# Redistribution of the adaLN modulation steps across the mLSTM mixer and its output projection

A Trainium2 kernel in Tile, reviewed for correctness before it was run.

## The reference

~~~python
import jax, jax.numpy as jnp
from jax import lax
import numpy as np
D_MODEL = 1024
BATCH = 1
SEQ = 512
DEPTH = 2
N_MIXERS = 2
N_MLSTM = (DEPTH + 1) // 2
N_HGRN = DEPTH // 2
CHUNK = 64
M_HEADS = 8
M_DV = D_MODEL // M_HEADS
M_DQK = M_DV // 2
M_QK = M_HEADS * M_DQK
M_V = M_HEADS * M_DV
M_PROJ = 2 * M_QK + 2 * M_V + 2 * M_HEADS
CONV_K = 4
IGATE_CAP = 15.0
HG_EXPAND = 128
HG_HEADS = D_MODEL // HG_EXPAND
HG_DK = HG_EXPAND
HG_DV = D_MODEL // HG_HEADS
HG_PROJ = 2 * HG_HEADS * HG_DK + 2 * D_MODEL
D_FF = 2816
N_EXPERTS = 8
TOP_K = 2
D_FF_EXPERT = D_FF // 2
EPS = 1e-6
NEG = -1e30
F_FLOOR = 1e-30
kernel_name = 'hybrid_mlstm_hgrn2_adaln_moe'
def rmsnorm(x, w):
    x32 = x.astype(jnp.float32)
    y = x32 * lax.rsqrt(jnp.mean(x32 * x32, axis=-1, keepdims=True) + EPS)
    return (y * w.astype(jnp.float32)).astype(x.dtype)
def head_rmsnorm(h, w):
    nh, dh = h.shape[1], h.shape[3]
    y = h * lax.rsqrt(jnp.mean(h * h, axis=-1, keepdims=True) + EPS)
    return y * w.astype(jnp.float32).reshape(1, nh, 1, dh)
def split_heads(a, nh):
    b, s, _ = a.shape
    return a.reshape(b, s, nh, -1).transpose(0, 2, 1, 3)
def merge_heads(a):
    b, h, s, d = a.shape
    return a.transpose(0, 2, 1, 3).reshape(b, s, h * d)
def to_chunks(a):
    b, h, s = a.shape[:3]
    return jnp.moveaxis(a.reshape((b, h, s // CHUNK, CHUNK) + a.shape[3:]), 2, 0)
def from_chunks(a):
    a = jnp.moveaxis(a, 0, 2)
    b, h, nc, l = a.shape[:4]
    return a.reshape((b, h, nc * l) + a.shape[4:])
def causal_conv(x, w, b):
    ch = x.shape[-1]
    y = lax.conv_general_dilated(x, w[:, None, :].astype(x.dtype), window_strides=(1,),
                                 padding=[(w.shape[0] - 1, 0)],
                                 dimension_numbers=('NWC', 'WIO', 'NWC'),
                                 feature_group_count=ch)
    return y + b.astype(x.dtype)
def mlstm_chunkwise(q, k, v, li, f_pre):
    bsz, nh, _, dk = q.shape
    dv = v.shape[-1]
    lf = jax.nn.log_sigmoid(f_pre)
    mask = jnp.tril(jnp.ones((CHUNK, CHUNK), dtype=bool))
    def step(carry, xs):
        c_st, n_st, m_st = carry
        qc, kc, vc, lic, lfc = xs
        b = jnp.cumsum(lfc, axis=-1)
        d = jnp.where(mask, b[..., :, None] - b[..., None, :] + lic[..., None, :], NEG)
        inter = b + m_st[..., None]
        m_t = jnp.maximum(inter, jnp.max(d, axis=-1))
        w_inter = jnp.exp(inter - m_t)
        s = jnp.einsum('bhtd,bhsd->bhts', qc, kc) * jnp.exp(d - m_t[..., None])
        num = (w_inter[..., None] * jnp.einsum('bhtd,bhdv->bhtv', qc, c_st)
               + jnp.einsum('bhts,bhsv->bhtv', s, vc))
        den = w_inter * jnp.einsum('bhtd,bhd->bht', qc, n_st) + jnp.sum(s, axis=-1)
        h = num / jnp.maximum(jnp.abs(den), jnp.exp(-m_t))[..., None]
        b_last = b[..., -1]
        dl = b_last[..., None] - b + lic
        m_new = jnp.maximum(b_last + m_st, jnp.max(dl, axis=-1))
        wk = jnp.exp(dl - m_new[..., None])
        decay = jnp.exp(b_last + m_st - m_new)
        c_new = decay[..., None, None] * c_st + jnp.einsum('bhs,bhsd,bhsv->bhdv', wk, kc, vc)
        n_new = decay[..., None] * n_st + jnp.einsum('bhs,bhsd->bhd', wk, kc)
        return (c_new, n_new, m_new), h
    init = (jnp.zeros((bsz, nh, dk, dv), jnp.float32),
            jnp.zeros((bsz, nh, dk), jnp.float32),
            jnp.zeros((bsz, nh), jnp.float32))
    _, hs = lax.scan(step, init, (to_chunks(q), to_chunks(k), to_chunks(v), to_chunks(li), to_chunks(lf)))
    return from_chunks(hs)
def hgrn2_chunkwise(q, k, log_f, v):
    bsz, nh, _, dk = q.shape
    dv = v.shape[-1]
    mask = jnp.tril(jnp.ones((CHUNK, CHUNK), dtype=bool))
    def step(s_st, xs):
        qc, kc, gc, vc = xs
        bc = jnp.cumsum(gc, axis=2)
        diff = bc[:, :, :, None, :] - bc[:, :, None, :, :]
        decay = jnp.exp(jnp.where(mask[:, :, None], diff, NEG))
        a = jnp.einsum('bhtd,bhsd,bhtsd->bhts', qc, kc, decay)
        o = (jnp.einsum('bhtd,bhdv->bhtv', qc * jnp.exp(bc), s_st)
             + jnp.einsum('bhts,bhsv->bhtv', a, vc))
        b_last = bc[:, :, -1]
        s_new = (jnp.exp(b_last)[..., None] * s_st
                 + jnp.einsum('bhsd,bhsv->bhdv', kc * jnp.exp(b_last[:, :, None] - bc), vc))
        return s_new, o
    init = jnp.zeros((bsz, nh, dk, dv), jnp.float32)
    _, os_ = lax.scan(step, init, (to_chunks(q), to_chunks(k), to_chunks(log_f), to_chunks(v)))
    return from_chunks(os_)
def mlstm_mixer(h, w_in, i_bias, f_bias, conv_w, conv_b, norm_w, w_out):
    proj = h @ w_in
    qk = jax.nn.silu(causal_conv(proj[..., :2 * M_QK], conv_w, conv_b))
    q = split_heads(qk[..., :M_QK], M_HEADS).astype(jnp.float32)
    k = split_heads(qk[..., M_QK:], M_HEADS).astype(jnp.float32) * (M_DQK ** -0.5)
    v = split_heads(proj[..., 2 * M_QK:2 * M_QK + M_V], M_HEADS).astype(jnp.float32)
    o = proj[..., 2 * M_QK + M_V:2 * M_QK + 2 * M_V]
    gates = proj[..., 2 * M_QK + 2 * M_V:].astype(jnp.float32)
    i_pre = gates[..., :M_HEADS] + i_bias.astype(jnp.float32)
    i_pre = IGATE_CAP * jnp.tanh(i_pre / IGATE_CAP)
    f_pre = gates[..., M_HEADS:] + f_bias.astype(jnp.float32)
    hh = mlstm_chunkwise(q, k, v, jnp.swapaxes(i_pre, 1, 2), jnp.swapaxes(f_pre, 1, 2))
    hh = merge_heads(head_rmsnorm(hh, norm_w)).astype(h.dtype) * jax.nn.sigmoid(o)
    return hh @ w_out
def hgrn2_mixer(h, w_in, lb, norm_w, w_out):
    proj = h @ w_in
    fd = HG_HEADS * HG_DK
    q = jax.nn.silu(proj[..., :fd]).astype(jnp.float32)
    f = proj[..., fd:2 * fd].astype(jnp.float32)
    i = proj[..., 2 * fd:2 * fd + D_MODEL].astype(jnp.float32)
    g = proj[..., 2 * fd + D_MODEL:]
    lb = lb.astype(jnp.float32)
    f_t = lb + (1.0 - lb) * jax.nn.sigmoid(f)
    log_f = jnp.log(jnp.maximum(f_t, F_FLOOR))
    k = (1.0 - lb) * jax.nn.sigmoid(-f)
    o = hgrn2_chunkwise(split_heads(q, HG_HEADS), split_heads(k, HG_HEADS),
                        split_heads(log_f, HG_HEADS), split_heads(i, HG_HEADS))
    o = merge_heads(head_rmsnorm(o, norm_w)).astype(h.dtype) * jax.nn.silu(g)
    return o @ w_out
def swiglu(t, wg, wu, wd):
    return (jax.nn.silu(t @ wg) * (t @ wu)) @ wd
def moe_swiglu(h, router_w, wg, wu, wd):
    bsz, s, d = h.shape
    t = h.reshape(bsz * s, d)
    logits = (t @ router_w).astype(jnp.float32)
    top_logits, top_idx = lax.top_k(logits, TOP_K)
    top_w = jax.nn.softmax(top_logits, axis=-1)
    gates = jnp.einsum('tk,tke->te', top_w, jax.nn.one_hot(top_idx, N_EXPERTS, dtype=jnp.float32)).astype(h.dtype)
    y = jnp.zeros_like(t)
    for e in range(N_EXPERTS):
        y = y + gates[:, e:e + 1] * swiglu(t, wg[e], wu[e], wd[e])
    return y.reshape(bsz, s, d)
def setup_inputs(seed: int = 0) -> dict:
    key = jax.random.key(seed)
    ks = iter(jax.random.split(key, 32))
    def nrm(shape, scale):
        return jax.random.normal(next(ks), shape, jnp.float32) * scale
    d = D_MODEL
    return {
        'x': nrm((BATCH, SEQ, d), 1.0),
        'c': nrm((BATCH, d), 1.0),
        'ada_w': nrm((DEPTH, d, 6 * d), 0.5 * d ** -0.5),
        'ada_b': nrm((DEPTH, 6 * d), 0.02),
        'norm1_w': 1.0 + nrm((DEPTH, d), 0.02),
        'norm2_w': 1.0 + nrm((DEPTH, d), 0.02),
        'final_norm_w': 1.0 + nrm((d,), 0.02),
        'm_w_in': nrm((N_MLSTM, d, M_PROJ), d ** -0.5),
        'm_i_bias': nrm((N_MLSTM, M_HEADS), 0.1),
        'm_f_bias': jnp.linspace(3.0, 6.0, M_HEADS, dtype=jnp.float32)[None, :] + nrm((N_MLSTM, M_HEADS), 0.1),
        'm_conv_w': nrm((N_MLSTM, CONV_K, 2 * M_QK), CONV_K ** -0.5),
        'm_conv_b': nrm((N_MLSTM, 2 * M_QK), 0.01),
        'm_norm_w': 1.0 + nrm((N_MLSTM, M_V), 0.02),
        'm_w_out': nrm((N_MLSTM, M_V, d), M_V ** -0.5),
        'h_w_in': nrm((N_HGRN, d, HG_PROJ), d ** -0.5),
        'h_lb_logits': nrm((N_HGRN, HG_HEADS * HG_DK), 0.5),
        'h_norm_w': 1.0 + nrm((N_HGRN, d), 0.02),
        'h_w_out': nrm((N_HGRN, d, d), d ** -0.5),
        'ffn_w_gate': nrm((N_MLSTM, d, D_FF), d ** -0.5),
        'ffn_w_up': nrm((N_MLSTM, d, D_FF), d ** -0.5),
        'ffn_w_down': nrm((N_MLSTM, D_FF, d), D_FF ** -0.5),
        'moe_router': nrm((N_HGRN, d, N_EXPERTS), d ** -0.5),
        'moe_w_gate': nrm((N_HGRN, N_EXPERTS, d, D_FF_EXPERT), d ** -0.5),
        'moe_w_up': nrm((N_HGRN, N_EXPERTS, d, D_FF_EXPERT), d ** -0.5),
        'moe_w_down': nrm((N_HGRN, N_EXPERTS, D_FF_EXPERT, d), D_FF_EXPERT ** -0.5),
    }
def reference(x, c, ada_w, ada_b, norm1_w, norm2_w, final_norm_w,
              m_w_in, m_i_bias, m_f_bias, m_conv_w, m_conv_b, m_norm_w, m_w_out,
              h_w_in, h_lb_logits, h_norm_w, h_w_out,
              ffn_w_gate, ffn_w_up, ffn_w_down,
              moe_router, moe_w_gate, moe_w_up, moe_w_down):
    cond = jax.nn.silu(c)
    gam = jax.nn.softmax(h_lb_logits.astype(jnp.float32), axis=0)
    lower_bounds = jnp.cumsum(gam, axis=0) - gam[:1]
    for layer in range(DEPTH):
        j = layer // N_MIXERS
        mod = (cond @ ada_w[layer] + ada_b[layer])[:, None, :]
        shift1, scale1, gate1, shift2, scale2, gate2 = jnp.split(mod, 6, axis=-1)
        hn = rmsnorm(x, norm1_w[layer]) * (1 + scale1) + shift1
        if layer % N_MIXERS == 0:
            y = mlstm_mixer(hn, m_w_in[j], m_i_bias[j], m_f_bias[j], m_conv_w[j], m_conv_b[j],
                            m_norm_w[j], m_w_out[j])
        else:
            y = hgrn2_mixer(hn, h_w_in[j], lower_bounds[j], h_norm_w[j], h_w_out[j])
        x = x + gate1 * y
        hn = rmsnorm(x, norm2_w[layer]) * (1 + scale2) + shift2
        if layer % 2 == 0:
            y = swiglu(hn, ffn_w_gate[j], ffn_w_up[j], ffn_w_down[j])
        else:
            y = moe_swiglu(hn, moe_router[j], moe_w_gate[j], moe_w_up[j], moe_w_down[j])
        x = x + gate2 * y
    return rmsnorm(x, final_norm_w)
_drawn_inputs = setup_inputs
def setup_inputs(seed=0):
    import zlib
    import numpy as np
    out = dict(_drawn_inputs(seed))
    spreads = {}
    factors = {'norm1_w': 5.102,
     'norm2_w': 3.244,
     'final_norm_w': 7.651,
     'm_i_bias': 8.0,
     'm_conv_b': 63.705,
     'm_norm_w': 7.907,
     'h_norm_w': 6.263}
    for name, (base, spread) in spreads.items():
        noise = np.random.default_rng([zlib.crc32(name.encode()), seed]).standard_normal(out[name].shape)
        drawn = base * np.exp(spread * noise) if base else spread * noise
        out[name] = __import__('jax').numpy.asarray(drawn.astype(out[name].dtype))
    for name, factor in factors.items():
        out[name] = (out[name] * factor).astype(out[name].dtype)
    return out
~~~

## The kernel before

This version passed the check below.

Parts that the change does not touch are left out, as marked.

~~~python
from contextlib import ExitStack
import numpy as np
import concourse.bacc as bacc
import concourse.bass as bass
import concourse.tile as tile
from concourse import mybir
from concourse.bass_utils import run_bass_kernel_spmd
F32 = mybir.dt.float32
F32R = mybir.dt.float32r
BF16 = mybir.dt.bfloat16
I32 = mybir.dt.int32
U32 = mybir.dt.uint32
AF = mybir.ActivationFunctionType
OP = mybir.AluOpType
AX = mybir.AxisListType
PSUM = bass.MemoryType.PSUM
DRAM = bass.MemoryType.DRAM
P = 128
D = 1024
T = 512
KT = D // P
NC = T // P
H = 8
DFF = 2816
FT = DFF // P
FE = 1408
ET = FE // P
NE = 8
EPS = 1e-6
RSQRT = (1595932665.0, (0.703952253, 1.68191391), (0.5, 1.5000003))
NEG = -1e30
F_FLOOR = 1e-30
H_ORDER = ("v0", "h2", "h4", "v1", "h6", "g0", "g4")
def _plan():
# ... lines 35 to 43 left out
    out_order = [(k, f) for k in k8 for f in range(4)] + [(k, f) for k in range(4) for f in range(4, 8)] + \
        [(k, f) for f in range(4, 8) for k in range(4, 8)]
    add("m_out", [("m_w_out", k, f) for k, f in out_order])
    for s in range(2):
        f0 = s * ET
# ... lines 49 to 65 left out
PLAN, AT = _plan()
NB = len(PLAN)
MB = KT * 2 * ET + KT * ET
assert NB % 8 == 0 and MB % 8 == 0
VEC = {}
# ... lines 71 to 75 left out
NVEC = _n
CAP = 152
NSLOT = NE * CAP
NROW = NSLOT + 2 * T
NY = NSLOT - CAP
# ... lines 81 to 112 left out
CONST, CC = _consts()
EARLY = 3
# ... lines 115 to 131 left out
class Weights:
# ... lines 133 to 139 left out
    def load(self, n):
        while self.next_load < min(n, len(self.plan)):
            src, s0, cnt = self.plan[self.next_load]
            pool = self.early.get(self.next_load) or self.raw[self.next_load % len(self.raw)]
            t = pool.tile([P, 2, 1024], F32, name=f"raw{self.next_load}", tag="raw")
# ... lines 145 to 149 left out
    def want(self, slot):
        nc, left = self.nc, []
        while self.next_slot < min(slot + 1, self.n_slots, self.freed + self.bufs):
# ... lines 153 to 156 left out
            hi = self.split.tile([P, 1024], F32R, name=f"whi{s}", tag="whi")
            lo = self.split.tile([P, 1024], F32R, name=f"wlo{s}", tag="wlo")
# ... lines 159 to 214 left out
class Plan:
    TABLES = {AF.Exp: ("exp_and_others", "natural_log_exp_and_others"), AF.Ln: ("natural_log", "natural_log_exp_and_others"),
# ... lines 217 to 261 left out
def weave(plan, main, sides, lanes, slack, backlog):
# ... lines 263 to 283 left out
    def force():
        fill()
        x = min(live, key=lambda x: (x[2], x[0]))
        step(x)
    for r in main:
# ... lines 289 to 301 left out
class Kernel:
    def __init__(self, nc, tc, ctx, a, dbg):
        self.nc, self.tc, self.ctx, self.a, self.dbg = Core(nc), tc, ctx, a, dbg
        nc = self.nc
        pool = lambda name, bufs, **kw: ctx.enter_context(tc.tile_pool(name=name, bufs=bufs, **kw))
# ... lines 307 to 316 left out
    def ps(self, name, shape=(P, 512), dt=F32):
        return self.pp.tile(list(shape), dt, name=name, tag="ps")
    def slot(self, name, shape=(P, 512), dt=F32):
        return self.big.tile(list(shape), dt, name=name, tag="big")
    def C(self, name, g="c"):
        return self.cst[g][:, CC[g, name]]
    def consts(self, g, pool, **kw):
        src = self.a["const_" + g]
        self.cst[g] = pool.tile([P, src.shape[1]], F32, name=f"cst_{g}", **kw)
# ... lines 326 to 329 left out
    def rsqrt(self, v, pool, name):
        V = self.nc.vector
        y, a = (pool.tile(list(v.shape), F32, name=f"{name}{i}", tag=f"{name}{i}") for i in "ya")
# ... lines 333 to 366 left out
    def setup(self):
        nc, a = self.nc, self.a
        c = self.const
        self.cond = self.adp.tile([P, D], F32, name="cond")
        nc.sync.dma_start(self.cond, self.a["c"].to_broadcast([P, D]))
        self.vec = c.tile([P, NVEC], F32, name="vec")
        nc.gpsimd.dma_start(self.vec, a["vec"])
        self.x = []
        for k in range(KT):
            t = self.xp.tile([P, T], F32, name=f"x{k}", tag="x")
# ... lines 377 to 380 left out
        self.one = c.tile([P, 1], F32, name="one")
        nc.vector.memset(self.one, 1.0)
        self.eps = c.tile([P, 1], F32, name="eps")
        nc.vector.memset(self.eps, EPS)
        self.mean = c.tile([P, P], F32, name="mean")
        nc.vector.memset(self.mean, 1.0 / D)
        self.mod = [c.tile([P, 6, 8], F32, name=f"mod{l}") for l in range(2)]
        self.A = [c.tile([P, 2, 8], F32, name=f"A{l}") for l in range(2)]
# ... lines 389 to 395 left out
    def ada_first(self, pool):
        nc = self.nc
        raws = {}
        AB, S = nc.scalar.activation, self.mod[0]
        b = pool.tile([P, KT], F32, name="ab", bufs=1)
        n1 = self.V("n1_0")
        nc.vector.scalar_tensor_tensor(b, self.bias(0, 1), 1.0, n1, op0=OP.add, op1=OP.mult)
        def load(d):
            if d < KT:
                raws[d] = pool.tile([P, 2, D], F32, name=f"ad{d}", tag="ad")
# ... lines 406 to 419 left out
    def ada_rest(self):
# ... lines 421 to 425 left out
        def load():
            for i in left if self.ada_room else ():
                pool = self.ada_room.pop(0)
                raws.append((pool.tile([P, D], F32, name=f"ar{i}", tag="ar", bufs=2), pool))
                nc.sync.dma_start(raws[-1][0], self.a["ada"][i])
                if not self.ada_room:
                    break
        load()
        yield
        for l, j in parts:
# ... lines 436 to 443 left out
            if j % 3 == 1:
                self.scale_of(l, j // 3)
    def ada(self, n=1):
        for _ in range(n):
            next(self.ada_g, None)
    def square(self, k):
# ... lines 450 to 452 left out
        sq = self.nrm.tile([P, T], F32, name="sq", tag="tmp" if k else "ssq", **({} if k else {"bufs": 1}))
# ... lines 454 to 460 left out
    def token_scale(self):
# ... lines 462 to 468 left out
        v = self.nrm.tile([P, NC], F32, name="ms", tag="ms", bufs=1)
        self.nc.vector.tensor_scalar(v, ps, EPS, None, op0=OP.add)
        self.rs = self.rsqrt(v, self.nrm, "rs")
    def norm(self, l, i, before=()):
# ... lines 473 to 476 left out
        rs = self.nrm.tile([P, T], F32, name="rs", tag="rs", bufs=1)
# ... lines 478 to 482 left out
        def s0(k):
            u[k] = self.nrm.tile([P, T], F32, name="u", tag="tmp")
            nc.vector.scalar_tensor_tensor(u[k], self.x[k], sc[:, k:k + 1], rs, op0=OP.mult, op1=OP.mult)
            his[k] = self.act.tile([P, T], F32R, name=f"hi{k}", tag="act")
            nc.scalar.activation(his[k], u[k], AF.Identity, bias=sh[:, k:k + 1])
        def s1(k):
            lo = self.act.tile([P, T], F32R, name=f"lo{k}", tag="act")
            nc.vector.scalar_tensor_tensor(lo, u[k], sh[:, k:k + 1], his[k].bitcast(F32), op0=OP.add, op1=OP.subtract)
            self.hn.append((his[k], lo))
        stages = [s1, s0, *before]
        n = len(stages) - 1
        for i in range(KT + n):
            for s, f in enumerate(stages):
                k = i - n + s
                if 0 <= k < KT:
                    f(k)
                    if s == 0:
                        yield k, self.hn[k]
    def resid(self, k, ps, l, j):
        self.nc.vector.scalar_tensor_tensor(self.x[k], ps, self.mod[l][:, j, k:k + 1], self.x[k],
                                            op0=OP.mult, op1=OP.add)
    def group_first(self, name, n, normed):
        accs = []
        b = AT[name]
        for k, x in normed:
            if k == 0:
                accs = [self.ps(f"{name}{j}") for j in range(n)]
            for j in range(n):
                self.mm3(accs[j], self.W.get(b), x, k == 0, k == KT - 1)
                b += 1
        return accs
    def tile_ws(self, b, xs, acc):
        n = len(xs)
        for k in range(n):
            self.mm3(acc, self.W.get(b + k), xs[k], k == 0, k == n - 1)
            if k % 2:
                yield
    def tile_tok(self, b, i, acc):
        mm = self.nc.tensor.matmul
        ts = slice(i * P, (i + 1) * P)
        for k in range(KT):
            hi, lo = self.W.get(b + 4 * k, 4, i == NC - 1)
            xh, xl = self.hn[k][0][:, ts], self.hn[k][1][:, ts]
            mm(acc, xh, hi, start=k == 0, stop=False)
            mm(acc, xh, lo, start=False, stop=False)
            mm(acc, xl, hi, start=False, stop=k == KT - 1)
            if k % 2:
                yield
    def out_proj(self, name, hh, l, side=lambda: None):
        b = AT[name]
        xs, accs = [], {}
        def mm(k, f):
            nonlocal b
            self.mm3(accs[f], self.W.get(b), xs[k], k == 0, k == KT - 1)
            b += 1
        def done(f):
            self.resid(f, accs.pop(f), l, 2)
            self.square(f)
        for f in range(4):
            accs[f] = self.ps(f"{name}{f}")
        for k in range(KT):
            x = next(hh)
            while x is None:
                yield "wait"
                x = next(hh)
            xs.append(x)
            for f in range(4):
                mm(k, f)
            yield
        for f in range(4):
            accs[4 + f] = self.ps(f"{name}{4 + f}")
            done(f)
        for k in range(4):
            for f in range(4, 8):
                mm(k, f)
        for f in range(4, 8):
            for k in range(4, KT):
                mm(k, f)
                side()
            done(f)
            yield
    def to_dmajor(self, tp, w, pool, name):
        tag = "act" if pool is self.act else "big"
        hi = pool.tile([P, T], F32R, name=f"yhi{name}", tag=tag)
        lo = pool.tile([P, T], F32R, name=f"ylo{name}", tag=tag)
        self.nc.scalar.activation(hi, tp, AF.Copy, scale=w)
        self.nc.vector.scalar_tensor_tensor(lo, tp, w, hi.bitcast(F32), op0=OP.mult, op1=OP.subtract)
        return hi, lo
    def mlstm(self):
        nc, tc = self.nc, self.tc
        V, S = nc.vector, nc.scalar
        ident = self.C("ident")
        with ExitStack() as ctx:
            one = ctx.enter_context(tc.tile_pool(name="one", bufs=1))
            self.consts("m", one)
            neg = self.C("neg", "m")
            R = one.tile([P, T], F32, name="R")
            nc.gpsimd.memset(R, 0.0)
            with tc.tile_pool(name="adf", bufs=6) as adf, tc.tile_pool(name="rawf", bufs=2) as rawf:
                self.W.early = {2: rawf, 3: rawf}
                a0 = self.ada_first(adf)
                S.activation(self.cond, self.cond, AF.Silu)
                for k in range(KT):
                    self.square(k)
                self.W.rush(2)
                accs = self.group_first("m_g0", 7, self.norm(0, 0, (a0,)))
            self.dump("hn0", [x for h in self.hn for x in h])
            self.big = ctx.enter_context(tc.tile_pool(name="big0", bufs=24))
            va_p = ctx.enter_context(tc.tile_pool(name="va", bufs=8))
            sm = ctx.enter_context(tc.tile_pool(name="sm", bufs=4))
            qk = {}
            def conv(f, ps):
                y = qk[f] = self.slot(f"qk{f}")
                cw = lambda j: self.V("cw", j * 8 + f)
                S.activation(y, ps, AF.Identity, scale=cw(3), bias=self.V("cb", f))
                for j in (1, 2, 3):
                    V.scalar_tensor_tensor(y[:, j:], ps[:, :T - j], cw(3 - j), y[:, j:], op0=OP.mult, op1=OP.add)
            def silu(f):
                S.activation(qk[f], qk[f], AF.Silu)
            g = accs[0]
            gb = self.V("gb")
            s8 = lambda name: self.slot(name)[0:8]
            ib = sm.tile([8, 1], F32, name="ib", tag="ib")
            th, li, z, az, lf, m, bc, w = (s8(n) for n in ("th", "li", "z", "az", "lf", "m", "bc", "w"))
# ... lines 607 to 612 left out
            cols = one.tile([P, NC, P], F32, name="cols")
            va, ys, og, hh, rsd, rows = {}, {}, {}, {}, {}, []
            ch = lambda t: t.rearrange("p (c t) -> p c t", t=P)
            def gates():
                S.activation(az, z, AF.Abs)
# ... lines 618 to 628 left out
                V.tensor_copy(w[:, 0:P], R[0:8, 0:P])
                V.tensor_tensor(ch(w[:, P:]), ch(R[0:8, P:]),
                                m[:, P - 1:T - P:P].unsqueeze(2).to_broadcast([8, NC - 1, P]), op=OP.add)
                V.tensor_sub(R[64:72], li, bc)
                yield
                S.activation(R[32:40], w, AF.Exp)
                S.activation(R[96:104], m, AF.Exp, scale=-1.0)
                nc.gpsimd.dma_start(self.GR[8:16], R[32:40])
                yield
                cp = self.ps("cp")
                for c in range(NC):
                    nc.tensor.transpose(cp[:, c * P:(c + 1) * P], R[:, c * P:(c + 1) * P], ident)
                yield
                V.tensor_copy(cols, cp.rearrange("p (c r) -> p c r", c=NC))
                rows.append(cols)
            todo = [(1, accs[3]), (5, accs[4]), (2, accs[5]), (6, accs[6])]
            def convs():
                for f in (0, 4):
                    silu(f)
                yield
                for n in range(3):
                    fs = [todo.pop(0) for _ in range(2)]
                    for f, ps in fs:
                        conv(f, ps)
                        yield
                    for f, _ in fs:
                        silu(f)
                    yield
            def main():
                for n, f in enumerate((3, 7)):
                    acc = self.ps(f"qk{f}")
                    yield from self.tile_ws(AT["m_qk"] + 8 * n, self.hn, acc)
                    todo.append((f, acc))
                    self.ada()
                for a in range(2):
                    for i in range(NC):
                        acc = self.ps(f"v{a}{i}")
                        yield from self.tile_tok(AT["m_v"] + 32 * a, i, acc)
                        t = va_p.tile([P, 4, P + 1], F32, name=f"va{a}{i}", tag="va")
                        S.activation(t[:, :, 0:P], acc.rearrange("p (h d) -> p h d", h=4), AF.Copy)
                        nc.gpsimd.memset(t[:, :, P:P + 1], 1.0)
                        va[a, i] = t
                        self.ada()
                for a in range(2):
                    for i in range(NC):
                        acc = self.ps(f"o{a}{i}")
                        yield from self.tile_tok(AT["m_o"] + 32 * a, i, acc)
                        t = og[a, i] = self.slot(f"og{a}{i}")
                        V.tensor_copy(t, acc)
                        self.ada(2)
                    for i in range(NC):
                        S.activation(og[a, i], og[a, i], AF.Sigmoid)
            def pair(p):
                q, k = qk[p], qk[4 + p]
                a, hl = p // 2, 2 * (p % 2)
                PT = []
                for s in range(2):
                    h = 2 * p + s
                    PT.append(self.slot(f"dt{h}"))
                    nc.gpsimd.dma_start(PT[s], self.GR[h:h + 1].to_broadcast([P, T]))
                wb = self.slot(f"wb{p}")
                for s in range(2):
                    h = 8 + 2 * p + s
                    nc.gpsimd.dma_start(wb[64 * s:64 * s + 64], self.GR[h:h + 1].to_broadcast([64, T]))
                for s in range(2):
                    nc.gpsimd.tensor_tensor(ch(PT[s]), ch(PT[s]), neg.unsqueeze(1).to_broadcast([P, NC, P]), op=OP.add)
                kp = self.ps(f"kp{p}")
                for c in range(NC):
                    nc.tensor.transpose(kp[:, c * P:(c + 1) * P], k[:, c * P:(c + 1) * P], ident)
                yield
                for s in range(2):
                    h = 2 * p + s
                    for c in range(NC):
                        S.activation(PT[s][:, c * P:(c + 1) * P], PT[s][:, c * P:(c + 1) * P], AF.Exp,
                                     bias=cols[:, c, 64 + h:65 + h])
                    yield
                kt = self.slot(f"kt{p}").rearrange("p (c s d) -> p c s d", c=NC, s=2)
                kpv = kp.rearrange("p (c s d) -> p c s d", c=NC, s=2)
                sps = [self.ps(f"S{2 * p + s}") for s in range(2)]
                for c in range(NC):
                    cs = slice(c * P, (c + 1) * P)
                    for s in range(2):
                        hs = slice(64 * s, 64 * s + 64)
                        nc.tensor.matmul(sps[s][:, cs], k[hs, cs], q[hs, cs], start=True, stop=True)
                for s in range(2):
                    wk = PT[s][:, P - 1::P].unsqueeze(2).to_broadcast([P, NC, 64])
                    V.scalar_tensor_tensor(kt[:, :, s, :], kpv[:, :, s, :], 0.125, wk, op0=OP.mult, op1=OP.mult)
                yield
                for s in range(2):
                    V.scalar_tensor_tensor(PT[s], sps[s], 0.125, PT[s], op0=OP.mult, op1=OP.mult)
                yield
                dec = sm.tile([P, NC], F32, name=f"dec{p}", tag="dec")
# ... lines 721 to 726 left out
                dn = sm.tile([P, NC, 2], F32, name=f"dn{p}", tag="dn")
                ssq = sm.tile([P, NC, 2], F32, name=f"ssqm{p}", tag="ssqm")
                def n0(c):
                    cs = slice(c * P, (c + 1) * P)
                    nu = nus[c] = self.ps(f"nu{p}{c}", (P, 2, P + 1))
                    if c < NC - 1:
                        cu = self.ps(f"cu{p}{c}", (P, P + 1))
                        new = st[c + 1] = sm.tile([P, 2, P + 1], F32, name=f"st{p}{c}", tag="st")
# ... lines 735 to 751 left out
                def n1(c):
                    nu = nus.pop(c)
                    if (a, c) not in ys:
                        ys[a, c] = self.slot(f"y{a}{c}")
                    y = ys[a, c][:, hl * P:(hl + 2) * P].rearrange("p (s d) -> p s d", s=2)
                    S.activation(y, nu[:, :, 0:P], AF.Copy)
                    V.scalar_tensor_tensor(dn[:, c], nu[:, :, P], -1.0, cols[:, c, 96 + 2 * p:98 + 2 * p],
                                           op0=OP.mult, op1=OP.max)
                    V.tensor_tensor(dn[:, c], dn[:, c], nu[:, :, P], op=OP.max)
                    sq = sm.tile([P, P], F32, name="sqm", tag="sqm", bufs=2)
                    for s in range(2):
                        S.activation(sq, y[:, s], AF.Square, accum_out=ssq[:, c, s:s + 1])
                for _ in skew(NC, n0, n1):
                    yield
                V.scalar_tensor_tensor(dn, dn, EPS, dn, op0=OP.mult, op1=OP.mult)
                V.scalar_tensor_tensor(dn, ssq, 1.0 / P, dn, op0=OP.mult, op1=OP.add)
                dn = self.rsqrt(dn, sm, "rsm")
                for s in range(2):
                    rsd[2 * p + s] = dn[:, :, s]
            def close(h):
                a, hl = h // 4, slice((h % 4) * P, (h % 4 + 1) * P)
                for c in range(NC):
                    y = ys[a, c][:, hl]
                    V.scalar_tensor_tensor(y, y, rsd[h][:, c:c + 1], og[a, c][:, hl], op0=OP.mult, op1=OP.mult)
                yield
                tp = self.ps(f"tph{h}")
                for c in range(NC):
                    nc.tensor.transpose(tp[:, c * P:(c + 1) * P], ys[a, c][:, hl], ident)
                yield
                hh[h] = self.to_dmajor(tp, self.V("mnw", h), self.big if h < 4 else self.act, f"h{h}")
            sides = [(lambda: True, gates()), (lambda: len(rows) > 0, convs())]
            sides += [(lambda p=p: 4 + p in qk and (0, 0) in va and len(rows) > 0, pair(p)) for p in range(4)]
            sides += [(lambda h=h: (h // 4, NC - 1) in og and h in rsd, close(h)) for h in range(4)]
            self.W.ahead = 4
            weave(nc.plan, main(), sides, 2, 0.0, 3.0)
            self.W.ahead = 3
            self.dump("y", [ys[a, c] for a in range(2) for c in range(NC)])
            def heads():
                todo = [close(h) for h in range(4, H)]
                for h in range(4):
                    for t in todo:
                        next(t, None)
                    yield hh[h]
                for h in range(4, H):
                    yield hh[h]
            for _ in self.out_proj("m_out", heads(), 0):
                pass
            self.dump("hh0", [x for h in range(H) for x in hh[h]])
    def ffn(self):
        nc, tc = self.nc, self.tc
        with ExitStack() as ctx:
            self.big = ctx.enter_context(tc.tile_pool(name="big1", bufs=30))
            self.ada_room += [ctx.enter_context(tc.tile_pool(name="adx", bufs=2))] * 2
            def swi(gp, up, f):
                g = self.slot(f"fg{f}")
                nc.scalar.activation(g, gp, AF.Silu)
                nc.vector.tensor_mul(g, g, up)
                hi, lo = self.slot(f"fhi{f}", dt=F32R), self.slot(f"flo{f}", dt=F32R)
                nc.scalar.activation(hi, g, AF.Copy)
                nc.vector.tensor_sub(lo, g, hi.bitcast(F32))
                return hi, lo
            def tile(b, xs, name):
                acc = self.ps(name)
                for _ in self.tile_ws(b, xs, acc):
                    pass
                return acc
            for s in range(2):
                h = []
                b = AT[f"f_in{s}"]
                if s == 0:
                    accs = self.group_first("f_in0", 4, self.norm(0, 1))
                    h = [swi(accs[0], accs[1], 0), swi(accs[2], accs[3], 1)]
                    b += 32
                while len(h) < ET:
                    f = len(h)
                    gp = tile(b, self.hn, f"fgp{s}{f}")
                    self.ada()
                    up = tile(b + 8, self.hn, f"fup{s}{f}")
                    self.ada()
                    b += 16
                    h.append(swi(gp, up, f))
                b = AT[f"f_down{s}"]
                for d in range(KT):
                    acc = tile(b + d * ET, h, f"fd{s}{d}")
                    self.resid(d, acc, 0, 5)
                    if s:
                        self.square(d)
                    self.ada()
            self.ada(100)
    def hgrn(self):
        nc, tc = self.nc, self.tc
        V, S = nc.vector, nc.scalar
        ident = self.C("ident")
        with ExitStack() as ctx:
            pool = lambda name, bufs: ctx.enter_context(tc.tile_pool(name=name, bufs=bufs))
            big, one, sm = pool("big2", 2), pool("one2", 1), pool("sm2", 4)
            new = lambda name, tag, bufs, shape=(P, 512): big.tile(list(shape), F32, name=name, tag=tag, bufs=bufs)
            self.consts("h", one)
            rm = self.C("rm", "h")
            lvm = one.tile([P, 7, 64], U32, name="lvm")
            self.consts("l", self.nrm, tag="tmp")
            V.tensor_copy(lvm, self.C("lv", "l").rearrange("p (l t) -> p l t", l=7))
            e = one.tile([P, 3, 8], F32, name="lbs")
# ... lines 855 to 861 left out
            lb, lb1 = e[:, 1], e[:, 2]
            QK, LF, Q1, v, g, hh = {}, {}, {}, {}, {}, {}
            def evac(n, qf):
                t = {}
# ... lines 866 to 891 left out
            def proj():
# ... lines 893 to 896 left out
                z = self.nrm.tile([P, T], F32, name="zero", tag="tmp")
# ... lines 898 to 929 left out
            def gated(hs):
                for h in hs:
                    S.activation(g[h], g[h], AF.Silu)
                for h in hs:
                    if h in hh:
                        V.tensor_mul(hh[h], hh[h], g[h])
                    on.add(h)
            def sel(qk, h):
                return bass.AP(tensor=qk.tensor, offset=qk.offset,
                               ap=[list(qk.ap[0]), [2 * h, T // (2 * h)], [h + T, 2], [1, h]])
            def core(h):
# ... lines 941 to 947 left out
                eb = sm.tile([P, NC], F32, name="eb", tag="eb")
# ... lines 949 to 955 left out
                A = new("A", "A", 3)
# ... lines 957 to 971 left out
                def l0(i):
# ... lines 973 to 977 left out
                    E = Es[i] = self.nrm.tile([P, T], F32, name=f"E{n}", tag="tmp")
                    b4, e4 = split(bc, n), split(E, n)
                    mid = b4[:, :, 0, n - 1:n].to_broadcast([P, T // (2 * n), n])
                    V.tensor_tensor(e4[:, :, 1], b4[:, :, 1], mid, op=OP.subtract)
                    V.tensor_tensor(e4[:, :, 0], mid, b4[:, :, 0], op=OP.subtract)
                    S.activation(E, E, AF.Exp)
                def l1_(i):
                    n = levels[i][1]
                    if n > 1:
                        M = Ms[i] = new(f"M{n}", "M", 3)
# ... lines 988 to 1016 left out
                for c in range(NC):
# ... lines 1018 to 1025 left out
                    if c < NC - 1:
                        n = sm.tile([P, P], F32, name="St", tag="St")
# ... lines 1028 to 1033 left out
                ssq = sm.tile([P, NC], F32, name="ssqh", tag="ssqh")
# ... lines 1035 to 1050 left out
                t = hh[h] = self.xp.tile([P, T], F32, name=f"hh{h}", tag="x")
# ... lines 1052 to 1055 left out
            def heads():
                for h in range(H):
                    while h not in hh or h not in on:
                        yield None
                    hi = self.act.tile([P, T], F32R, name=f"hhi{h}", tag="act")
                    lo = self.act.tile([P, T], F32R, name=f"hlo{h}", tag="act")
                    S.activation(hi, hh[h], AF.Copy)
                    V.tensor_sub(lo, hh[h], hi.bitcast(F32))
                    self.x[h] = self.xp.tile([P, T], F32, name=f"xr{h}", tag="x")
                    nc.gpsimd.dma_start(self.x[h], self.X[h])
                    yield hi, lo
            out = self.out_proj("h_out", heads(), 1, lambda: next(self.side, None))
            def main():
                yield from proj()
# ... lines 1070 to 1073 left out
            done, on = {-2, -1}, set()
            weave(nc.plan, main(), [(lambda h=h: h in LF, core(h)) for h in range(H)], 3, -0.3, 3.0)
            return out
    def router(self):
# ... lines 1078 to 1083 left out
    def pre_route(self, pool, lps, xt):
# ... lines 1085 to 1104 left out
        def evac(i, j):
            xt[i][j] = self.act.tile([P, 512], F32, name=f"xt{i}{j}", tag="act")
# ... lines 1107 to 1118 left out
        for k in range(4, KT):
# ... lines 1120 to 1122 left out
            if k == KT - 2:
                self.lgs = pool.tile([NE, T], F32, name="lgs")
# ... lines 1125 to 1133 left out
        for i in range(NC):
            for j in range(2):
                zt[i][j] = self.act.tile([P, 512], F32, name=f"zt{i}{j}", tag="act")
                nc.scalar.activation(zt[i][j], xt[i][j], AF.Copy, scale=self.rs[:, i:i + 1])
        self.zt = zt
    def route(self, pool, lps, xt):
        nc, tc = self.nc, self.tc
        V, S = nc.vector, nc.scalar
        n3 = [P, NC, NE]
        t = lambda name, dt=F32, shape=n3: pool.tile(list(shape), dt, name=name)
# ... lines 1144 to 1173 left out
        def picks(e, i, w):
            t = self.nrm.tile([P, T], F32, name=f"pick{e}{i}", tag=("tmp", "rs")[i == 3], **({"bufs": 1} if i == 3 else {}))[:, :CAP]
# ... lines 1176 to 1215 left out
        def rest(sl, ok, gate):
# ... lines 1217 to 1248 left out
            return g, r, n_over
        self.last_rows = lambda i: picks(NE - 1, i, mask[:, i, NE - 1:NE])
        return pick, rest, *spread()
    def moe(self, out, stop):
        nc, tc = self.nc, self.tc
        V, S = nc.vector, nc.scalar
        with ExitStack() as ctx:
            pool = lambda name, bufs: ctx.enter_context(tc.tile_pool(name=name, bufs=bufs))
            rp = pool("rp", 1)
            self.consts("r", rp)
            self.fw = rp.tile([P, 2, 512], F32, name="fw")
            nc.gpsimd.dma_start(self.fw.rearrange("p j c -> p (j c)"), self.a["fnw"].to_broadcast([P, D]))
            self.sel = [rp.tile([n, T], F32R, name=f"sel{n}") for n in (P, CAP - P)]
            self.bef = rp.tile([P, P], BF16, name="bef")
            nc.gpsimd.tensor_copy(self.bef, self.C("before", "r"))
            self.one_b = rp.tile([P, P], BF16, name="one_b")
            nc.gpsimd.memset(self.one_b, 1.0)
            lps = self.ps("lps", (P, NC, NE))
            xt = [[None, None] for _ in range(NC)]
            self.side = self.pre_route(rp, lps, xt)
            for _ in out:
                pass
            self.dump("x3", self.x)
            if stop == "hgrn":
                return
            for _ in self.side:
                pass
            pick, rest, *slots = self.route(rp, lps, xt)
            with ExitStack() as ctx:
                pools = [ctx.enter_context(tc.tile_pool(name=n, bufs=2)) for n in ("xe", "he", "wk", "rawm")]
                self.W.raw.append(pools.pop())
                self.W.loads = 3
                g, r, n_over = self.experts(*pools, xt, pick, lambda: rest(*slots))
            self.finish(xt, g, r)
            n = nc.values_load(n_over, min_val=0, max_val=2 * T)
# ... lines 1284 to 1286 left out
    def overflow(self, xt):
        nc, tc = self.nc, self.tc
        V, S = nc.vector, nc.scalar
# ... lines 1290 to 1292 left out
        with tc.tile_pool(name="ov", bufs=1) as op:
            hn = [op.tile([P, T], F32, name=f"ohn{k}") for k in range(KT)]
# ... lines 1295 to 1299 left out
            with tc.For_i(0, NE, 1) as e:
                gm = op.tile([P, NC], F32, name="ogm")
                nc.sync.dma_start(gm, self.GM[bass.ds(e, 1)].rearrange("e p i -> p (e i)"))
                hs = []
                for f in range(ET):
                    w = op.tile([P, 2, KT, P], F32, name=f"ow{f}", tag="ow")
# ... lines 1306 to 1311 left out
                    h = op.tile([P, T], F32, name=f"oh{f}")
# ... lines 1313 to 1315 left out
                for d in range(KT):
                    if d % 4 == 0:
                        s0 = d * ET // KT
                        w = op.tile([P, 6, KT * P], F32, name=f"owd{d}", tag="owd")
# ... lines 1320 to 1325 left out
                    y = op.tile([P, T], F32, name=f"oy{d}", tag="oy")
# ... lines 1327 to 1333 left out
    def experts(self, xp, hp, wk, xt, pick, rest):
        nc, W = self.nc, self.W
        V, S = nc.vector, nc.scalar
# ... lines 1337 to 1339 left out
        def fetch(e):
            rows[e] = [[self.xp.tile([P, T], F32, name=f"xr{q}{j}{e}", tag="x")[:HC] for j in range(2)]
# ... lines 1342 to 1346 left out
        def place(e):
            xs[e] = xp.tile([P, KT, 2, CAP], F32R, name=f"x{e}", tag="x")
        def turn(e, k0, kn):
# ... lines 1350 to 1361 left out
            def t0():
                nonlocal t
                t = wk.tile([P, 3, CAP], F32, name=f"xm{e}{k0}", tag="xm", bufs=1)[:, :kn]
# ... lines 1365 to 1375 left out
        def act(e, f, gu):
            t = hp.tile([P, 2, CAP], F32, name=f"t{e}{f}", tag="t", bufs=4)
            h = hs[e, f] = hp.tile([P, 2, CAP], F32R, name=f"h{e}{f}", tag="h", bufs=ET + EARLY + 2)
# ... lines 1379 to 1393 left out
        def down(e, d, yp):
# ... lines 1395 to 1397 left out
            if dd == 0:
                ys[e, j] = (wk.tile([P, 4 * CAP], F32, name=f"y{e}{j}", tag="y", bufs=2), self.ps(f"yp{e}{j}"),
                            self.ps(f"yq{e}{j}", (R2, 512) if final else (4 * R2, P)))
            if d == 0:
                ys[e] = [wk.tile([P, 2, 512], F32, name=f"yt0{e}", tag="yt0", bufs=1),
                         wk.tile([4 * R2, 2, P], F32, name=f"yt1{e}", tag="yt1", bufs=1)]
            (y4, *tp), yt = ys[e, j], ys[e]
            y = wk.tile([P, CAP], F32, name=f"y{e}{d}", tag="yd", bufs=2)
# ... lines 1406 to 1417 left out
            def b3():
                if final:
                    for q, n in enumerate((P, R2)):
                        hi, lo = (self.xp.tile([P, T], F32R, name=f"ly{x}{q}", tag="x")[:n] for x in "hl")
# ... lines 1422 to 1445 left out
        def add(i, j):
            for c in range(2):
                y = self.xp.tile([P, T], F32, name=f"yg{i}{j}{c}", tag="x")
                nc.gpsimd.indirect_dma_start(out=y, out_offset=None, in_=self.Y[j],
                                             in_offset=bass.IndirectOffsetOnAxis(ap=r["else"][:, c, i:i + 1], axis=0))
                W.at(3 + c, lambda y=y, c=c: V.scalar_tensor_tensor(xt[i][j], y, g["else"][:, c, i:i + 1], xt[i][j],
                                                                    op0=OP.mult, op1=OP.add))
        b = AT["moe"]
# ... lines 1454 to 1497 left out
    def finish(self, xt, g, r):
        nc, tc = self.nc, self.tc
        V, S = nc.vector, nc.scalar
        with tc.tile_pool(name="fin", bufs=4) as fp:
            ssq = fp.tile([P, 2, NC], F32, name="zs", bufs=1)
            zr = fp.tile([P, NC], F32, name="zr", bufs=1)
            o = [fp.tile([P, 2, 512], F32, name=f"o{i}", tag="o") for i in range(NC)]
            ys = [self.xp.tile([P, T], F32, name=f"yl{i}", tag="x") for i in range(NC)]
# ... lines 1506 to 1520 left out
            def f1(n):
                v = fp.tile([P, 2], F32, name=f"fv{n}", tag="fv")
# ... lines 1523 to 1527 left out
    def norm_out(self, xt):
        nc, tc = self.nc, self.tc
        with tc.tile_pool(name="fin2", bufs=2) as fp:
            for i in range(NC):
                ssq = fp.tile([P, 2], F32, name=f"os{i}", tag="os")
                v = fp.tile([P, 1], F32, name=f"ov{i}", tag="ov")
                o = fp.tile([P, 2, 512], F32, name=f"oo{i}", tag="oo")
# ... lines 1535 to 1540 left out
    def run(self, stop=None):
        tc, nc = self.tc, self.nc
        self.XG = [self.dram.tile([NROW, 512], F32, name=f"XG{j}") for j in range(2)]
        self.Y = [self.dram.tile([NY, 512], F32, name=f"Y{j}") for j in range(2)]
        self.YL = self.dram.tile([CAP, 512], F32, name="YL")
        self.X = self.dram.tile([KT, P, T], F32, name="X")
        self.GM = self.dram.tile([NE, P, NC], F32, name="GM")
        self.GR = self.dram.tile([16, T], F32, name="GR")
        self.ctx.enter_context(tc.manual_schedule())
        with tc.tile_pool(name="adp", bufs=1) as self.adp:
# ... lines 1551 to 1560 left out
        with tc.tile_pool(name="rt", bufs=1) as rt:
            self.rw, self.rwa = (rt.tile([P, KT, NE], F32, name=n) for n in ("rw", "rwa"))
            self.rwb = rt.tile([P, NE], F32, name="rwb")
            nc.gpsimd.dma_start(self.rw, self.a["router"])
            self.moe(self.hgrn(), stop)
def _pack(inp):
    f = lambda n: np.asarray(inp[n])
    m_in = f("m_w_in")[0]
    gates = np.zeros((D, P), np.float32)
# ... lines 1570 to 1577 left out
    for i, (n, k, c) in enumerate(PLAN):
        w[i // 8, :, i % 8, :] = mats[n][k * P:(k + 1) * P, c * P:(c + 1) * P]
    blk = lambda a: a.reshape(NE, a.shape[1] // P, P, a.shape[2] // P, P)
    gu = np.stack([blk(f("moe_w_gate")[0]), blk(f("moe_w_up")[0])], 1)
    gu = gu.transpose(0, 4, 1, 2, 3, 5).reshape(NE, -1, P, P)
    dn = blk(f("moe_w_down")[0]).transpose(0, 3, 1, 2, 4).reshape(NE, -1, P, P)
    moe = np.concatenate([gu, dn], 1).reshape(NE * MB // 8, 8, P, P).transpose(0, 2, 1, 3)
    col = lambda v: v.reshape(-1, P).T
    gb = np.zeros((P, 1), np.float32)
    gb[0:8, 0] = f("m_i_bias")[0]
    gb[32:40, 0] = f("m_f_bias")[0]
    vec = np.concatenate([
        col(f("ada_b")[0]), col(f("ada_b")[1]), col(f("norm1_w")[0]), col(f("norm1_w")[1]),
        col(f("norm2_w")[0]), col(f("norm2_w")[1]), col(f("m_conv_w")[0].reshape(-1)), col(f("m_conv_b")[0]),
        col(f("m_norm_w")[0]), col(f("h_lb_logits")[0]), col(f("h_norm_w")[0]), gb], 1)
    ada = f("ada_w")
    a0 = ada[0][:, 0:2048].reshape(D, 2, KT, P).transpose(2, 3, 1, 0)
    ar = np.concatenate([ada[0].reshape(D, 6, D)[:, 2:], ada[1].reshape(D, 6, D)], 1)
    ar = ar.transpose(1, 2, 0).reshape(80, P, D)
    return {
        "w": w.reshape(NB // 8, P, 1024), "moe": moe.reshape(-1, P, 1024), "vec": vec, **CONST,
        "x": f("x")[0].T.reshape(KT, P, T).transpose(1, 0, 2), "ada0": a0, "ada": ar, "c": f("c"),
        "router": f("moe_router")[0].reshape(KT, P, NE).transpose(1, 0, 2), "fnw": f("final_norm_w")[None],
    }
def _program(arrays, dbg=(), stop=None):
    nc = bacc.Bacc("TRN2", target_bir_lowering=False, num_devices=1)
    a = {n: nc.dram_tensor(f"in_{n}", v.shape, F32, kind="ExternalInput").ap() for n, v in arrays.items()}
    a["out"] = nc.dram_tensor("out_0", [T, D], F32, kind="ExternalOutput").ap()
    d = {n: nc.dram_tensor(f"dbg_{n}", [P, w], F32, kind="ExternalOutput").ap() for n, w in dbg}
# ... lines 1607 to 1616 left out
~~~

## The change

The remaining adaLN modulation columns are computed in small steps by the `ada_rest` generator, interleaved with other work so that their weight loads and dot products hide behind matmuls. This version moves twelve of the mixer's steps out of the V and O projection loops and into the output projection. Eight go before the last four heads are handed over, and four go between the second group's matmuls through a new `mid` hook on `out_proj`. The aim is to even out DMA and elementwise load while keeping every modulation vector ready before its consumer.

~~~diff
--- before.py
+++ after.py
@@ -527,9 +527,9 @@
             mm(acc, xh, lo, start=False, stop=False)
             mm(acc, xl, hi, start=False, stop=k == KT - 1)
             if k % 2:
                 yield
-    def out_proj(self, name, hh, l, side=lambda: None):
+    def out_proj(self, name, hh, l, side=lambda: None, mid=lambda: None):
         b = AT[name]
         xs, accs = [], {}
         def mm(k, f):
             nonlocal b
@@ -554,8 +554,9 @@
             done(f)
         for k in range(4):
             for f in range(4, 8):
                 mm(k, f)
+            mid()
         for f in range(4, 8):
             for k in range(4, KT):
                 mm(k, f)
                 side()
@@ -667,16 +668,18 @@
                         t = va_p.tile([P, 4, P + 1], F32, name=f"va{a}{i}", tag="va")
                         S.activation(t[:, :, 0:P], acc.rearrange("p (h d) -> p h d", h=4), AF.Copy)
                         nc.gpsimd.memset(t[:, :, P:P + 1], 1.0)
                         va[a, i] = t
-                        self.ada()
+                        if i < 2:
+                            self.ada()
                 for a in range(2):
                     for i in range(NC):
                         acc = self.ps(f"o{a}{i}")
                         yield from self.tile_tok(AT["m_o"] + 32 * a, i, acc)
                         t = og[a, i] = self.slot(f"og{a}{i}")
                         V.tensor_copy(t, acc)
-                        self.ada(2)
+                        if i < 2:
+                            self.ada(2)
                     for i in range(NC):
                         S.activation(og[a, i], og[a, i], AF.Sigmoid)
             def pair(p):
                 q, k = qk[p], qk[4 + p]
@@ -792,10 +795,11 @@
                     for t in todo:
                         next(t, None)
                     yield hh[h]
                 for h in range(4, H):
+                    self.ada(2)
                     yield hh[h]
-            for _ in self.out_proj("m_out", heads(), 0):
+            for _ in self.out_proj("m_out", heads(), 0, mid=self.ada):
                 pass
             self.dump("hh0", [x for h in range(H) for x in hh[h]])
     def ffn(self):
         nc, tc = self.nc, self.tc
~~~

## The check

The check is the build for the chip, then a run in the instruction-level simulator with its race detector on. The run must end, and the outputs must be finite and agree with the reference within bounds. The ways it can end:

A. it passes
B. a data race: two accesses to the same memory (SBUF, PSUM or DRAM) that nothing orders, a PSUM bank conflict among them
C. a semaphore race: a wait that different increments can meet, or an increment or clear that is not ordered with a wait and can change what the wait sees
D. deadlock or hang: instructions wait on each other for ever, whether the build finds the cycle, the simulator stops, or the run times out
E. NaN or inf turns up in an output or on the way
F. wrong values: finite, but they differ from the reference by more than the check allows
G. a read of memory that was never written or still holds another tile's data, or an access out of bounds
H. the build refuses the kernel: no space, an operand or instruction that the hardware rules do not allow, or a check of the builder such as low-precision accumulation
I. the chip stops the program with an error

## The review, before the run

**Step count, the main risk.** `ada_rest` is a generator, so correctness depends on how many `next` calls precede each use of `mod` or `A`.
- Before, `main` made 2 (qk) + 8 (v) + 16 (o) = 26 calls.
- Now it makes 2 + 2·2 (v, `if i < 2`) + 2·2·2 (o) = 14.
- `heads()` adds 4·2 = 8, because `out_proj` pulls all KT = 8 items and the last four each run `self.ada(2)` first. That gives 22.
- `mid` runs once per `k in range(4)`, adding 4, for 26 in total.

The generator state on entering `ffn` is therefore unchanged.

**First consumer.** `done(f)` for f 0..3 runs `self.resid(f, accs.pop(f), l, 2)`, which reads `mod[0][:, 2]`. At that point 22 calls have been made. The packed order in `ar` starts with layer 0, j = 2, so this column group takes the priming call plus 8 steps, and perhaps one more call for a tail after the last yield. That is 10 at most, so it is ready.

**Second consumer.** `self.norm(0, 1)` needs j = 3, j = 4 and `scale_of(0, 1)`. This takes 1 + 24 calls. If the scale code sits after the last yield, the 26th call runs it. There is no spare call, but the 26th call is the last `mid`, which precedes the f 4..7 `done` steps and the whole of `ffn`. The margin equals that of the passing version.

**Third consumer.** `resid(d, acc, 0, 5)` comes after 18 further calls in `f_in0`, so 44 against about 34 needed. `self.ada(100)` still drains anything left before `adx` closes.

**Raw buffers.** `load()` takes one entry of `ada_room` per tile, with tag `ar` and `bufs=2`. The visible room protocol is independent of where the calls sit. A pending prefetch already crossed from the mixer into `ffn` before this change, so the pool's lifetime already covers the new call sites. The sync queue waits on consumers emitted earlier.

**PSUM.** The `ada` array holds output channels on partitions and inputs along the free axis, against `cond` broadcast to 128 partitions. That points to free-axis dot products, with no accumulator bank. Even one bank would fit. During the `heads` calls the four `tph` tiles are already evacuated, because `close` finishes in its third `next`. During `mid` only accumulators 4..7 remain open. Interposing elementwise work does not alter any start/stop flag.

**Other `out_proj` user.** `hgrn` passes four positional arguments, so `mid` keeps its no-op default. `mid=self.ada` is a bound method with n = 1. `self` is in scope in `heads`.

**Least trusted place: `weave`.** It interleaves by the estimated plan, and removing `ada` work from `main` changes those estimates from v(0,2) onward.
- Everything up to qk7 is unchanged, so `todo` holds its last pair as before when `convs` pops it.
- `big0` has 24 slots. With pairs 2 and 3 both live: 4 qk + 8 scratch + 8 ys + 4 og = 24.
- In the closing phase: 8 ys + 8 og + 8 hh = 24.
- A main stream running further ahead of the pairs could exceed this. Less elementwise work in `main` should instead let the sides run earlier, which frees qk sooner.
- The opposite hazard is a pair reaching `va[a, c]` before `main` creates it. The start condition names only `(0, 0) in va`, and the guard, if any, is in omitted lines.

This remains the residual doubt.

**Numerics and races.** The same operations run on the same operands. Tile derives the semaphores from tile accesses, and no new memory is shared.

Chances: A 83%, B 2%, C 1%, D 6%, E 1%, F 3%, G 1%, H 3%, I 0%.

Forecast: A

## The result

The version passed the check. It also gave the right result on a Trainium2 chip.

## An earlier try

An earlier version of this change read memory that it had not written, or went out of bounds:

~~~text
RuntimeError: Attempt to read data for sbuf tensor A0_121 (id: 22) accessed memory that's uninitialized
~~~

From that version to this one:

~~~diff
--- before.py
+++ after.py
@@ -790,19 +790,19 @@
             self.W.ahead = 3
             self.dump("y", [ys[a, c] for a in range(2) for c in range(NC)])
             def heads():
                 todo = [close(h) for h in range(4, H)]
                 for h in range(4):
                     for t in todo:
                         next(t, None)
                     yield hh[h]
                 for h in range(4, H):
-                    self.ada(2 if h < 6 else 1)
+                    self.ada(2)
                     yield hh[h]
             for _ in self.out_proj("m_out", heads(), 0, mid=self.ada):
                 pass
             self.dump("hh0", [x for h in range(H) for x in hh[h]])
     def ffn(self):
         nc, tc = self.nc, self.tc
         with ExitStack() as ctx:
             self.big = ctx.enter_context(tc.tile_pool(name="big1", bufs=30))
             self.ada_room += [ctx.enter_context(tc.tile_pool(name="adx", bufs=2))] * 2
~~~

## Which parts matter

Each of these was run through the same check:

- the change without its part at lines 558 to 558 (from `for f in range(4, 8):`) of the kernel before: read memory that it had not written, or went out of bounds ("RuntimeError: Attempt to read data for sbuf tensor A0_121 (id: 22) accessed memory that's uninitialized")
- the change without its part at lines 671 to 671 (from `self.ada()`) of the kernel before: passed the check

## Why

The change moves generator steps, so what has to hold is a count. `ada_rest` advances once per `next`, and each reader of `mod` or `A` needs enough calls before it.

**The count.** In the old version `main` makes 2 calls after the two qk tiles, 8 in the V loop and 2·8 = 16 in the O loop, which is 26. The new version makes 2 + 2·2 + 2·2·2 = 14 there. `heads()` adds 4·2 = 8, because `out_proj` draws all KT = 8 heads and each of the last four runs `self.ada(2)` first. `mid()` adds one call per trip of `for k in range(4)`. The total is 26 again when `ffn` starts.

**Why 26.** `ffn` begins with `self.group_first("f_in0", 4, self.norm(0, 1))`, and no `self.ada()` in `ffn` comes before it. The norm scales by `sc`, whose definition is left out; the tile named `A0` is `self.A[0]`. Its second half comes from `self.scale_of(l, j // 3)` under `if j % 3 == 1`, so at j = 4. `_pack` lays layer 0 out from j = 2. If the generator follows that order with eight tiles per j, the call that reaches the first `yield` plus 3·8 = 24 steps make 25. A tail after the last yield would take a 26th.

**What the runs decide.** The earlier try used `self.ada(2 if h < 6 else 1)`, so `heads()` gave 6 and the total was 24. It stopped on a read of uninitialised `A0_121`. Dropping the `mid()` line leaves 14 + 8 = 22, and it stopped with the same message. This version, with 26, passes. Putting the V-loop calls back gives 30 and also passes. So 22 and 24 are too few, 26 and 30 are enough, and 25 was not run. The generator does not need exactly 26 at this point; it needs the layer-0 scale to be finished. The smallest slip shown to break the kernel is thus two missing steps, and it was made once.

**The first gate.** `done(f)` for f = 0..3 reads `mod[0][:, 2]` through `self.resid(f, accs.pop(f), l, 2)`, after the loop that draws all heads. At that point 22 calls have been made, against about 9 or 10 needed. Both failing runs named `A0`, a tile that a later consumer reads, which agrees with this column being ready.

**Later readers.** In the first half of `ffn` nine trips make two calls each. With 26 before them that is 44 when `self.resid(d, acc, 0, 5)` first runs, against about 34. `self.ada(100)` would finish anything left.

**The open accumulation groups.** `mid()` falls between matmuls into accumulators 4..7. Each comes from `self.ps`, whose default is 128 × 512 fp32, a full bank per tile by the Trainium skill's "PSUM — Partial Sum Buffer". The start and stop conditions, `k == 0` and `k == KT - 1`, do not depend on the hook. The other caller, `h_out`, passes no `mid` and gets the empty default.

**Not settled.** The bodies of `ada_rest`, `weave` and `norm` are partly left out, so the exact call that writes the scale is inferred, and the totals count the printed calls; a call in a line left out would add to each of them. That the altered load on `main` upsets neither the slots of `big0` nor the `va` reads in `pair` is shown by the runs, not by a printed line.

## On a chip

This version also gave the right result on a Trainium2 chip, so its values there are not in doubt. For the two failing variants no chip run is shown, and nothing shown says the chip would report a read of unwritten SBUF; the simulator's message is the only detector in evidence.

## The review in hindsight

The forecast was right, and the step count decided it: 14 + 8 + 4 = 26, the same as before. "There is no spare call, but the 26th call is the last `mid`" put the thin margin at the norm that opens `ffn`. The runs confirm that place: 22 and 24 calls both end in an unwritten read of `A0_121`. Whether there is truly no spare call stays open, since 25 was not run.

The review named `weave` as the least trusted place. Both failures shown came from the call count of other versions, and none from the interleaving. The review had headed the count "the main risk" and settled it by equal totals, so it was no error to leave `weave` as the remaining doubt. That doubt was fair, since any guard on the later `va` reads is in lines left out.

The other counts, 22 calls before the first `done` and 44 before the j = 5 column is read, agree with the code.

## What to carry to other kernels

When calls that advance a generator are moved between loops, count the calls before each reader of what it produces, in the old and the new code, with real trip counts. Check that no reader is left with fewer calls than it needs, the tightest one first; here two calls fewer gave a read of unwritten memory. Count conditional calls such as `2 if h < 6 else 1` trip by trip, and treat a small hook between matmuls as load-bearing if it carries part of the total.
